# Weight streaming of the expert pass: adjacent weight pieces reloaded by one double-width DMA, with the matching buffer layout and load counts

A Trainium2 kernel in raw Bass, reviewed for correctness before it was run.

## The reference

~~~python
import jax, jax.numpy as jnp
from jax import lax
import numpy as np
D_MODEL = 1024
BATCH = 1
SEQ = 512
DEPTH = 1
GRID_W = 64
D_CONV = 512
CONV_K = 31
NA_HEADS = 8
NA_HEAD_DIM = 64
D_NA = NA_HEADS * NA_HEAD_DIM
D_IN = 2 * D_CONV + 3 * D_NA
D_MIX = D_CONV + D_NA
WIN_H = 8
WIN_W = 16
QB = WIN_W
KBW = 2 * WIN_W
N_COL_BLOCKS = GRID_W // QB
N_EXPERTS = 32
TOP_K = 4
D_FF = D_MODEL
SWIGLU_LIMIT = 7.0
SWIGLU_ALPHA = 1.702
MOE_BLOCK = 128
EPS = 1e-5
kernel_name = "hybrid_conformer_conv_natten2d_moe_encoder"
def rmsnorm(x, g):
    xf = x.astype(jnp.float32)
    y = xf * lax.rsqrt(jnp.mean(xf * xf, axis=-1, keepdims=True) + EPS) * g.astype(jnp.float32)
    return y.astype(x.dtype)
def conformer_conv(a, g, conv_w, conv_b, ln_g, ln_b):
    u = a * jax.nn.sigmoid(g)
    u = lax.conv_general_dilated(
        u, conv_w[:, None, :].astype(u.dtype), window_strides=(1,),
        padding=[(CONV_K // 2, CONV_K // 2)],
        dimension_numbers=("NWC", "WIO", "NWC"),
        feature_group_count=D_CONV) + conv_b
    uf = u.astype(jnp.float32)
    mu = jnp.mean(uf, axis=-1, keepdims=True)
    var = jnp.mean(jnp.square(uf - mu), axis=-1, keepdims=True)
    un = (uf - mu) * lax.rsqrt(var + EPS) * ln_g.astype(jnp.float32) + ln_b.astype(jnp.float32)
    return jax.nn.silu(un).astype(a.dtype)
def neighbourhood_attention(q, k, v, rpb):
    B, S, H, Dh = q.shape
    rows = S // GRID_W
    kh = min(WIN_H, rows)
    scale = Dh ** -0.5
    qg = q.reshape(B, rows, N_COL_BLOCKS, QB, H, Dh)
    kg = k.reshape(B, rows, GRID_W, H, Dh)
    vg = v.reshape(B, rows, GRID_W, H, Dh)
    col = jnp.arange(GRID_W, dtype=jnp.int32).reshape(N_COL_BLOCKS, QB)
    c0 = jnp.clip(col - WIN_W // 2, 0, GRID_W - WIN_W)
    blk_start = jnp.clip(jnp.arange(N_COL_BLOCKS, dtype=jnp.int32) * QB - WIN_W // 2, 0, GRID_W - KBW)
    key_col = blk_start[:, None] + jnp.arange(KBW, dtype=jnp.int32)[None, :]
    col_valid = (key_col[:, None, :] >= c0[:, :, None]) & (key_col[:, None, :] < c0[:, :, None] + WIN_W)
    dcol_idx = jnp.clip(key_col[:, None, :] - col[:, :, None], -(WIN_W - 1), WIN_W - 1) + (WIN_W - 1)
    valid = col_valid[None, :, None, :, None, :]
    def row_fn(args):
        i, q_row = args
        r0 = jnp.clip(i - kh // 2, 0, rows - kh)
        k_slab = lax.dynamic_slice_in_dim(kg, r0, kh, axis=1)
        v_slab = lax.dynamic_slice_in_dim(vg, r0, kh, axis=1)
        k_blk = k_slab[:, :, key_col]
        v_blk = v_slab[:, :, key_col]
        s = jnp.einsum("bnqhd,brnkhd->bnhqrk", q_row, k_blk,
                       preferred_element_type=jnp.float32) * scale
        drow_idx = r0 + jnp.arange(kh, dtype=jnp.int32) - i + (WIN_H - 1)
        bias = rpb[:, drow_idx[None, None, :, None], dcol_idx[:, :, None, :]]
        s = s + jnp.moveaxis(bias, 0, 1)[None].astype(jnp.float32)
        s = jnp.where(valid, s, jnp.float32(-1e30))
        p = jax.nn.softmax(s.reshape(B, N_COL_BLOCKS, H, QB, kh * KBW), axis=-1)
        p = p.reshape(B, N_COL_BLOCKS, H, QB, kh, KBW).astype(v.dtype)
        return jnp.einsum("bnhqrk,brnkhd->bnqhd", p, v_blk)
    out = lax.map(row_fn, (jnp.arange(rows, dtype=jnp.int32), jnp.moveaxis(qg, 1, 0)))
    return jnp.moveaxis(out, 0, 1).reshape(B, S, H * Dh)
def mixer(xn, w_in, b_in, conv_w, conv_b, ln_g, ln_b, rpb, w_out, b_out):
    B, S, _ = xn.shape
    proj = jnp.einsum("bsd,de->bse", xn, w_in) + b_in
    glu_a, glu_g, q, k, v = jnp.split(
        proj, [D_CONV, 2 * D_CONV, 2 * D_CONV + D_NA, 2 * D_CONV + 2 * D_NA], axis=-1)
    conv_out = conformer_conv(glu_a, glu_g, conv_w, conv_b, ln_g, ln_b)
    na_out = neighbourhood_attention(q.reshape(B, S, NA_HEADS, NA_HEAD_DIM),
                                     k.reshape(B, S, NA_HEADS, NA_HEAD_DIM),
                                     v.reshape(B, S, NA_HEADS, NA_HEAD_DIM), rpb)
    mixed = jnp.concatenate([conv_out, na_out], axis=-1)
    return jnp.einsum("bse,ed->bsd", mixed, w_out) + b_out
def moe(xn, w_router, b_router, w_gate, b_gate, w_up, b_up, w_down, b_down):
    B, S, D = xn.shape
    T = B * S
    xt = xn.reshape(T, D)
    logits = (xt @ w_router + b_router).astype(jnp.float32)
    top_vals, top_idx = lax.top_k(logits, TOP_K)
    gates = jax.nn.softmax(top_vals, axis=-1)
    tk = T * TOP_K
    exp_flat = top_idx.reshape(tk)
    tok_flat = jnp.arange(tk, dtype=jnp.int32) // TOP_K
    gate_flat = gates.reshape(tk)
    order = jnp.argsort(exp_flat)
    s_exp, s_tok, s_gate = exp_flat[order], tok_flat[order], gate_flat[order]
    sizes = jnp.bincount(exp_flat, length=N_EXPERTS).astype(jnp.int32)
    offsets = jnp.cumsum(sizes) - sizes
    padded = (sizes + MOE_BLOCK - 1) // MOE_BLOCK * MOE_BLOCK
    pad_ends = jnp.cumsum(padded)
    pad_offsets = pad_ends - padded
    dest = pad_offsets[s_exp] + jnp.arange(tk, dtype=jnp.int32) - offsets[s_exp]
    cap = tk + N_EXPERTS * MOE_BLOCK
    n_blocks = cap // MOE_BLOCK
    tok_pad = jnp.zeros((cap,), jnp.int32).at[dest].set(s_tok)
    gate_pad = jnp.zeros((cap,), jnp.float32).at[dest].set(s_gate)
    blk_exp = jnp.minimum(
        jnp.searchsorted(pad_ends, jnp.arange(n_blocks, dtype=jnp.int32) * MOE_BLOCK, side="right"),
        N_EXPERTS - 1).astype(jnp.int32)
    x_blocks = xt[tok_pad].reshape(n_blocks, MOE_BLOCK, D)
    def expert_block(args):
        xb, e = args
        gt = jnp.minimum(xb @ w_gate[e] + b_gate[e], SWIGLU_LIMIT)
        up = jnp.clip(xb @ w_up[e] + b_up[e], -SWIGLU_LIMIT, SWIGLU_LIMIT)
        hdn = (up + 1.0) * (gt * jax.nn.sigmoid(SWIGLU_ALPHA * gt))
        return hdn @ w_down[e] + b_down[e]
    y = lax.map(expert_block, (x_blocks, blk_exp)).reshape(cap, D)
    y = y * gate_pad[:, None].astype(y.dtype)
    out = jax.ops.segment_sum(y, tok_pad, num_segments=T)
    return out.reshape(B, S, D)
def setup_inputs(seed: int = 0) -> dict:
    key = jax.random.key(seed)
    ks = jax.random.split(key, 22)
    def nrm(k, shape, scale):
        return jax.random.normal(k, shape, jnp.float32) * scale
    return {
        "x": nrm(ks[0], (BATCH, SEQ, D_MODEL), 1.0),
        "g_mix": 1.0 + nrm(ks[1], (DEPTH, D_MODEL), 0.02),
        "w_in": nrm(ks[2], (DEPTH, D_MODEL, D_IN), D_MODEL ** -0.5),
        "b_in": nrm(ks[3], (DEPTH, D_IN), 0.01),
        "conv_w": nrm(ks[4], (DEPTH, CONV_K, D_CONV), CONV_K ** -0.5),
        "conv_b": nrm(ks[5], (DEPTH, D_CONV), 0.01),
        "ln_g": 1.0 + nrm(ks[6], (DEPTH, D_CONV), 0.02),
        "ln_b": nrm(ks[7], (DEPTH, D_CONV), 0.01),
        "rpb": nrm(ks[8], (DEPTH, NA_HEADS, 2 * WIN_H - 1, 2 * WIN_W - 1), 0.02),
        "w_out": nrm(ks[9], (DEPTH, D_MIX, D_MODEL), D_MIX ** -0.5),
        "b_out": nrm(ks[10], (DEPTH, D_MODEL), 0.01),
        "g_ffn": 1.0 + nrm(ks[11], (DEPTH, D_MODEL), 0.02),
        "w_router": nrm(ks[12], (DEPTH, D_MODEL, N_EXPERTS), D_MODEL ** -0.5),
        "b_router": nrm(ks[13], (DEPTH, N_EXPERTS), 0.01),
        "w_gate": nrm(ks[14], (DEPTH, N_EXPERTS, D_MODEL, D_FF), D_MODEL ** -0.5),
        "b_gate": nrm(ks[15], (DEPTH, N_EXPERTS, D_FF), 0.01),
        "w_up": nrm(ks[16], (DEPTH, N_EXPERTS, D_MODEL, D_FF), D_MODEL ** -0.5),
        "b_up": nrm(ks[17], (DEPTH, N_EXPERTS, D_FF), 0.01),
        "w_down": nrm(ks[18], (DEPTH, N_EXPERTS, D_FF, D_MODEL), D_FF ** -0.5),
        "b_down": nrm(ks[19], (DEPTH, N_EXPERTS, D_MODEL), 0.01),
        "g_final": 1.0 + nrm(ks[20], (D_MODEL,), 0.02),
    }
def reference(x, g_mix, w_in, b_in, conv_w, conv_b, ln_g, ln_b, rpb, w_out, b_out,
              g_ffn, w_router, b_router, w_gate, b_gate, w_up, b_up, w_down, b_down, g_final):
    h = x
    for l in range(DEPTH):
        xn = rmsnorm(h, g_mix[l])
        h = h + mixer(xn, w_in[l], b_in[l], conv_w[l], conv_b[l], ln_g[l], ln_b[l],
                      rpb[l], w_out[l], b_out[l])
        xn = rmsnorm(h, g_ffn[l])
        h = h + moe(xn, w_router[l], b_router[l], w_gate[l], b_gate[l], w_up[l], b_up[l],
                    w_down[l], b_down[l])
    return rmsnorm(h, g_final)
_drawn_inputs = setup_inputs
def setup_inputs(seed=0):
    import zlib
    import numpy as np
    out = dict(_drawn_inputs(seed))
    spreads = {}
    factors = {'ln_b': 4.794,
     'rpb': 4.608,
     'b_gate': 8.0,
     'b_up': 8.0,
     'b_down': 8.0,
     'g_final': 8.702,
     'b_in': 2.667}
    for name, (base, spread) in spreads.items():
        noise = np.random.default_rng([zlib.crc32(name.encode()), seed]).standard_normal(out[name].shape)
        drawn = base * np.exp(spread * noise) if base else spread * noise
        out[name] = __import__('jax').numpy.asarray(drawn.astype(out[name].dtype))
    for name, factor in factors.items():
        out[name] = (out[name] * factor).astype(out[name].dtype)
    return out
~~~

## The kernel before

This version passed the check below.

Parts that the change does not touch are left out, as marked.

~~~python
import numpy as np
import concourse.bass as bass
from concourse import mybir
from contextlib import ExitStack
F32 = mybir.dt.float32
F32R = mybir.dt.float32r
BF16 = mybir.dt.bfloat16
I32 = mybir.dt.int32
U32 = mybir.dt.uint32
ALU = mybir.AluOpType
ACT = mybir.ActivationFunctionType
AX = mybir.AxisListType
P = 128
SEQ, D_MODEL = 512, 1024
GRID_W, N_ROWS = 64, 8
QB = 16
NQ = GRID_W // QB
D_CONV, CONV_K = 512, 31
PAD = CONV_K // 2
HEADS, HEAD_DIM = 8, 64
WIN_H, WIN_W = 8, 16
N_EXPERTS, TOP_K, D_FF = 32, 4, 1024
EPS = 1e-5
SWIGLU_LIMIT, SWIGLU_ALPHA = 7.0, 1.702
NEG = 1e30
KD = D_MODEL // P
CC = D_CONV // P
HALF = D_MODEL // 2
RPB_H, RPB_W = 2 * WIN_H - 1, 2 * WIN_W - 1
RPB_PITCH = 64
RUN = WIN_H * RPB_PITCH
CAP = 128
SMALL = CAP // 2
NO_TOKEN = 2 * SEQ
EXTRA = (SEQ - 1) // CAP
MAX_OVERFLOW = (SEQ * TOP_K - 1) // CAP
N_BLOCKS = N_EXPERTS + MAX_OVERFLOW
LATE = N_EXPERTS - 2
COLS = N_BLOCKS + 2 - N_BLOCKS % 2
NJ = NQ * TOP_K
UNITS = 7
PIECES, PIECE = 12, 2048
KPP = PIECE // D_MODEL
HIGH_RING = 4
AHEAD = HIGH_RING - 1
GATE, UP, DOWN = 0, 4, 8
RAW = D_MODEL
SILU_TOP = float(SWIGLU_ALPHA * SWIGLU_LIMIT / (1.0 + np.exp(-SWIGLU_ALPHA * SWIGLU_LIMIT)))
TAIL = 8 + PIECES * (N_EXPERTS - 1)
EXTRA_BASE = PIECES * N_EXPERTS
def encoder_kernel(nc, x, g_mix, w_in, b_in, conv_w, conv_b, ln_g, ln_b, rpb, w_out, b_out,
                   g_ffn, w_router, b_router, w_gate, b_gate, w_up, b_up, w_down, b_down,
                   g_final, out):
    ctx = ExitStack()
    with ctx:
        def sem(name):
            return ctx.enter_context(nc.semaphore(name))
        rpb_pad = nc.dram_tensor("rpb_pad", [QB, HEADS * RPB_H + 1, RPB_PITCH], F32, kind="Internal").ap()
        xn2_rows = nc.dram_tensor("xn2_rows", [SEQ, D_MODEL], F32, kind="Internal").ap()
        y_rows = nc.dram_tensor("y_rows", [N_BLOCKS * CAP, D_MODEL], F32, kind="Internal").ap()
        free = [-(-nc.sbuf_base // 64) * 64]
        def area(name, shape, dt=F32):
            at = free[0]
            size = int(np.prod(shape[1:])) * (2 if dt == BF16 else 4)
            free[0] = at + -(-size // 128) * 128 if name == "area_u" else at + -(-size // 32) * 32
            return nc.alloc_sbuf_tensor_at(name, shape, dt, offset=at), at
        def sb(name, shape, dt=F32):
            return area(name, shape, dt)[0]
        def over(name, at, word, shape, dt=F32R):
            return nc.alloc_sbuf_tensor_at(name, shape, dt, offset=at + 4 * word)
        h = sb("h", [P, NQ, D_MODEL])
        ring, ring_at = area("ring", [P, UNITS, KD * HALF])
        area_a, a_at = area("area_a", [P, 4096])
        area_q, q_at = area("area_q", [P, 2048])
        area_k, k_at = area("area_k", [P, 2048])
        area_v, v_at = area("area_v", [P, 2048])
        area_u, u_at = area("area_u", [P, CC * (SEQ + 2 * PAD)])
        area_m, m_at = area("area_m", [P, 4096])
        area_t, t_at = area("area_t", [P, HEADS * 384])
        w_high = over("w_high", ring_at, 0, [P, HIGH_RING, PIECE])
        piece_at = [(ring_at, i * PIECE) for i in (10, 11, 9, 8, 4, 5, 6, 7, 12, 13)] + [(u_at, 0), (a_at, 2048)]
        w_raw = [over(f"w_raw{i}", *piece_at[i], [P, PIECE], F32) for i in range(PIECES)]
        w_low = [over(f"w_low{i}", *piece_at[i], [P, PIECE]) for i in range(PIECES)]
        bias_gu = over("bias_gu", v_at, 1024, [P, D_MODEL])
        bias_d = over("bias_d", a_at, 1024, [P, D_MODEL])
        xT_high = over("xT_high", k_at, 0, [P, 2, 4 * CAP])
        xT_low = over("xT_low", k_at, 1024, [P, 2, 4 * CAP])
        x0T_high = over("x0T_high", m_at, 1024, [P, 2, 4 * CAP])
        x0T_low = over("x0T_low", m_at, 2048, [P, 2, 4 * CAP])
        hT_high = over("hT_high", m_at, 2048, [P, 2, 4 * CAP])
        hT_low = over("hT_low", m_at, 3072, [P, 2, 4 * CAP])
        xS = over("xS", k_at, 0, [P, KD, 2, SMALL])
        hS = over("hS", m_at, 2048, [P, KD, 2, SMALL])
        bias_u = over("bias_u", t_at, 1024, [P, D_MODEL])
        fold_d = over("fold_d", m_at, 1024, [SMALL, D_MODEL])
        gate_rows = over("gate_rows", q_at, 512, [P, NQ, P])
        gate_cols = over("gate_cols", v_at, 128, [P, NQ, P])
        gate_high = over("gate_high", q_at, 384, [P, NJ])
        gate_low = over("gate_low", q_at, 400, [P, NJ])
        late_1h = over("late_1h", *piece_at[DOWN], [P, 2, NQ, P])
        late_high = [over("late_high0", m_at, 1024, [P, D_MODEL]), over("late_high1", q_at, 0, [P, D_MODEL])]
        late_low = [over("late_low0", m_at, 2048, [P, D_MODEL]), over("late_low1", q_at, 1024, [P, D_MODEL])]
        pos_1h = over("pos_1h", t_at, 0, [P, NJ, CAP])
        blk_1h = over("blk_1h", t_at, NJ * CAP, [P, NJ, COLS + 4])
        iota_i = over("iota_i", m_at, 1024, [P, 384], I32)
        iota_u = area_m[:, 1408:1792]
        before = area_m[:, 1792:1920]
        def unit(s):
            return ring[:, s, :].rearrange("p (k f) -> p k f", k=KD)
        xnT_high = over("xnT_high", a_at, 0, [P, KD, SEQ])
        xnT_low = over("xnT_low", ring_at, 6 * 4096, [P, KD, SEQ])
        glu_high = over("glu_high", ring_at, 0, [P, 4, KD, P])
        q0_high = over("q0_high", v_at, 1024, [P, KD, P])
        q_high = over("q_high", ring_at, 1 * 4096, [P, 4, KD, P])
        k_high = over("k_high", ring_at, 2 * 4096, [P, 4, KD, P])
        v_high = over("v_high", ring_at, 3 * 4096, [P, KD, HALF])
        win_low = [over(f"win_low{i}", ring_at, i * 4096, [P, KD, HALF]) for i in range(1, 6)]
        wout_low = [over(f"wout_low{i}", ring_at, p * 4096, [P, KD, HALF]) for i, p in enumerate((6, 1))]
        wout_high = [over(f"wout_high{i}", ring_at, p * 4096, [P, KD, HALF]) for i, p in enumerate((2, 3))]
        conv_high = over("conv_high", m_at, 0, [P, CC, SEQ])
        conv_low = [over(f"conv_low{i}", u_at, 512 * i, [P, SEQ]) for i in range(CC)]
        attn_high = over("attn_high", ring_at, 4 * 4096, [P, 4, SEQ])
        attn_low = over("attn_low", ring_at, 2048, [P, 4, SEQ])
        groups = [(1 + i % 2, i // 2) for i in range(8)] + [(3, c) for c in range(4)] + [(4, c) for c in range(4)]
        def split_parts(g):
            if g >= 16:
                ks = slice(2 * (g - 16), 2 * (g - 16) + 2)
                return unit(5)[:, ks, :], v_high[:, ks, :], win_low[4][:, ks, :]
            place, c = groups[g]
            cols = slice(c * P, (c + 1) * P)
            high = glu_high[:, g % 4] if g < 8 else q0_high[:, :, :] if g == 8 else (q_high, k_high)[place - 3][:, c]
            return unit(place)[:, :, cols], high, win_low[place - 1][:, :, cols]
        qT = area_q[:, :].rearrange("p (k t) -> p k t", k=4)
        kT = area_k[:, :].rearrange("p (k t) -> p k t", k=4)
        v_sb = area_v[:, :].rearrange("p (n f) -> p n f", n=NQ)
        u_pad = area_u[:, :].rearrange("p (c t) -> p c t", c=CC)
        mixedT = area_m[:, 0:2048].rearrange("p (k t) -> p k t", k=CC)
        xn_tile = area_q[:, :].rearrange("p (b d) -> p b d", b=2)
        gmix_row = area_k[:, 0:1024]
        zeros = area_t[:, 2112:2112 + HALF]
# ... lines 141 to 165 left out
        ROW_BUFS, ROW_SEMS = len(row_buf), 6
# ... lines 167 to 173 left out
        cmp = area_u[:, 1024:1024 + MAX_OVERFLOW * N_EXPERTS]
        first_pos = over("first_pos", u_at, 1536, [P, NQ, CAP])
        first_tok = over("first_tok", u_at, 2048, [P, NQ, 2])
        junk_norm = [area_t[:, 0:1024], area_t[:, 1024:2048]]
        junk = area_t[:, 0:1024]
# ... lines 179 to 240 left out
        pair = [ctx.enter_context(nc.psum_tensor(f"pair{i}", [P, 1024], F32)) for i in range(4)]
# ... lines 242 to 244 left out
        wout_loaded = [sem(f"wout_loaded{i}") for i in range(2)]
        raw_piece = [sem(f"raw_piece{i}") for i in range(PIECES)]
        rows_loaded = sem("rows_loaded")
        bout_added = sem("bout_added")
# ... lines 249 to 326 left out
        low_ready = sem("low_ready")
        piece_used = sem("piece_used")
        sel_in_ready = sem("sel_in_ready")
        gate_rows_ready = sem("gate_rows_ready")
        gate_rows_turned = sem("gate_rows_turned")
        gate_cols_ready = sem("gate_cols_ready")
# ... lines 333 to 360 left out
        extra_stored = sem("extra_stored")
        rank_step = sem("rank_step")
        ranks_ready = sem("ranks_ready")
        rows_back = [sem(f"rows_back{k}") for k in range(ROW_SEMS)]
        extra_back = [sem(f"extra_back{n}") for n in range(NQ)]
        extra_added = sem("extra_added")
        combined = sem("combined")
        ss3_ready = sem("ss3_ready")
        final_ready = sem("final_ready")
        out_stored = sem("out_stored")
        def row_bcast(ap, n, offset=0):
            return bass.AP(ap.tensor, ap.offset + offset, [[0, P], [1, n]])
        def by_block(ap):
            return ap[0].rearrange("(r n c) d -> n c r d", r=N_ROWS, c=QB)
        x_blocks, out_blocks = by_block(x), by_block(out)
        win_v = w_in[0].rearrange("(k p) f -> p k f", p=P)
        wout_v = w_out[0].rearrange("(k p) f -> p k f", p=P)
        w_rows = [w[0].rearrange("e (p k) f -> e p (k f)", k=KD) for w in (w_gate, w_up, w_down)]
        def piece_src(i, e):
            return w_rows[i // 4][e, :, (i % 4) * PIECE:(i % 4 + 1) * PIECE]
        def table_of(n, hd):
            if n == 0:
                return T_edge[:, hd, 1, :]
            if n == NQ - 1:
                return T_edge[:, hd, 0, :]
            return T_mid[:, hd, :]
        KEYS = 2 * P
        OUT_BANKS = ((0, 1), (2, 3), (4, 6), (5, 7))
        PT_BANKS = (4, 6)
        ROUTE_BANKS = (4, 6, 5, 7)
        WOUT_PARTS = ((1, 2), (1, 3), (0, 2), (0, 3), (1, 0), (1, 1), (0, 0), (0, 1))
        TAP_STEPS = 18
        CENTRE_AT, SQUARE_AT, TURN_AT = 19, 20, 23
        MEAN_OF, VAR_OF = {14: 0, 15: 1, 17: 2, 18: 3}, {29: 0, 30: 1, 31: 2, 32: 3}
        next_tap, last_tap = [0] * CC, [0] * CC
        steps = [(n, hd) for n in range(NQ) for hd in range(HEADS)]
        NS = len(steps)
        def normalised_at(i, first):
            return (i - first) // HEADS if i >= first and (i - first) % HEADS == 0 and (i - first) // HEADS < NQ else None
        def turned_at(i, behind):
            at = [10, TURN_AT, 26, 34]
            return at.index(i - behind) if i - behind in at else None
        late_sum = [pair[1], pair[2], pair[3], pair[0]]
        block = ctx.enter_context(nc.Block())
        @block.sync
        def _(sp):
# ... lines 407 to 418 left out
            for pair in range(HEADS // 2):
# ... lines 420 to 426 left out
                if pair == 0:
                    sp.wait_ge(zeros_ready, 1)
                    sp.dma_start(spare, zeros[0:CAP].unsqueeze(1).to_broadcast([CAP, spare.shape[1], spare.shape[2]])).then_inc(halves_zeroed, 16)
            def load(i, e):
                sp.dma_start(w_raw[i][:, :], piece_src(i, e)).then_inc(raw_piece[i], 16)
            sp.wait_ge(proj_done, 12)
            sp.dma_start(unit(1), wout_v[:, :, HALF:]).then_inc(wout_loaded[1], 16)
            sp.wait_ge(proj_done, 20)
            sp.dma_start(unit(6), wout_v[:, :, 0:HALF]).then_inc(wout_loaded[0], 16)
            for i in range(3):
                load(i, 0)
            sp.wait_ge(zeros_ready, 2)
            sp.wait_ge(halves_zeroed, 16)
            sp.wait_ge(y_stored, 16)
            blocks = y_rows[0:LATE * CAP, :].rearrange("(p i) (j f) -> p (i j) f", p=P, f=HALF)
            sp.dma_start(blocks, zero_rows.unsqueeze(1).to_broadcast([P, blocks.shape[1], HALF])).then_inc(halves_zeroed, 16)
            sp.wait_ge(wout_done, 2 * NQ)
            for i in range(3, 7):
                load(i, 0)
            sp.wait_ge(xn2_stored, 16 * NQ)
            sp.wait_ge(xn2_transposed, 2 * NQ)
            sp.wait_ge(xg_loaded, 16)
            for i in (7, 8, 9, 11):
                load(i, 0)
            def reload(i, e, at):
                sp.wait_ge(piece_used, at + 1)
                load(i, e)
            def expert_at(b):
                return sp.value_load(order[0:1, bass.ds(b, 1)], min_val=0, max_val=N_EXPERTS - 1)
            sp.wait_ge(order_ready, 1)
            second = expert_at(1)
            for i in range(GATE, DOWN):
                if i == UP:
                    sp.wait_ge(gate_rows_ready, 1)
                    load(10, 0)
                reload(i, second, i)
            with sp.Fori(0, N_EXPERTS - 2) as j:
                e = expert_at(j + 2)
                for i in range(DOWN):
                    reload(i, e, PIECES * j + 8 + i)
                e = expert_at(j + 1)
                for i in range(DOWN, PIECES):
                    reload(i, e, PIECES * j + 8 + i)
            final = expert_at(N_EXPERTS - 1)
            for c in range(4):
                sp.wait_ge(piece_used, PIECES * (N_EXPERTS - 2) + 8 + UP + c + 1)
                sp.dma_start(w_raw[UP + c][:, :], piece_src(DOWN + c, final)).then_inc(raw_piece[UP + c], 16)
            trips = sp.value_load(n_ovf[0:1, 0:1], min_val=0, max_val=MAX_OVERFLOW)
            with sp.If(trips > 0):
                sp.wait_ge(late_added, NQ)
                with sp.Fori(0, trips) as t:
                    e = sp.value_load(ovf_exp[0:1, bass.ds(t, 1)], min_val=0, max_val=N_EXPERTS - 1)
                    for i in range(PIECES):
                        reload(i, e, EXTRA_BASE - PIECES + PIECES * t + i)
            for n in range(NQ):
                sp.wait_ge(final_ready, n + 1)
                sp.dma_start(out_blocks[n], out_tile[n]).then_inc(out_stored, 16)
            sp.wait_ge(out_stored, 16 * NQ)
        @block.gpsimd
        def _(pool):
            g = nc.gpsimd
# ... lines 488 to 537 left out
            def gather(b, first_row=0):
                if not (isinstance(b, int) and b == 0):
                    g.tensor_copy(tok_now[:, :], tok_tab[:, bass.ds(b, 1)])
                    pool.drain()
                g.indirect_dma_start(out=xg[first_row:CAP, :], out_offset=None, in_=xn2_rows,
                                     in_offset=bass.IndirectOffsetOnAxis(ap=tok_now[0:CAP - first_row, 0:1], axis=0),
                                     bounds_check=SEQ - 1, oob_is_err=False).then_inc(xg_loaded, 16)
            pool.wait_ge(table_ready, 1)
            pool.wait_ge(xn2_stored, 16 * NQ)
# ... lines 547 to 553 left out
            def expert_at(b):
                return pool.value_load(order[0:1, bass.ds(b, 1)], min_val=0, max_val=N_EXPERTS - 1)
            def gather_next(b, first_row=0):
                pool.wait_ge(xg_loaded, 16 * b)
# ... lines 558 to 566 left out
            def pool_pass(j, odd, small, stores=True):
# ... lines 568 to 570 left out
                if odd:
                    store_used(j - 1, 0)
                    pool.wait_ge(y_stored, 16 * (j + 1))
                pool.wait_ge(piece_used, PIECES * j + 8 + UP + 1)
                (select_half if small else select_in)(e)
                if stores and not odd:
# ... lines 577 to 586 left out
            e = expert_at(1)
            pool.wait_ge(piece_used, UP + 1)
            pool.wait_ge(xg_loaded, 32)
            select_half(e)
# ... lines 591 to 601 left out
            for k, (r, n) in enumerate(row_order):
# ... lines 603 to 605 left out
                elif k < ROW_BUFS:
                    pool.wait_ge(piece_used, PIECES * (N_EXPERTS - 2) + 8 + GATE + (k - 1) // 2 + 1)
                else:
                    pool.wait_ge(combined, k - ROW_BUFS + 1)
# ... lines 610 to 619 left out
            with pool.If(trips > 0):
                pool.wait_ge(late_added, NQ)
                gather_next(N_EXPERTS)
                with pool.Fori(0, trips) as t:
                    e = pool.value_load(ovf_exp[0:1, bass.ds(t, 1)], min_val=0, max_val=N_EXPERTS - 1)
                    pool.wait_ge(piece_used, EXTRA_BASE - PIECES + PIECES * t + UP + 1)
                    select_in(e)
                    gather_next(t + N_EXPERTS + 1)
# ... lines 628 to 639 left out
        def _(act):
# ... lines 641 to 712 left out
            def attn_high_part(n):
                act.wait_ge(o_transposed, n + 1)
                for c in range(4):
                    s.activation(attn_high[:, c, n * P:(n + 1) * P], bank[5][:, c * P:(c + 1) * P], ACT.Identity,
                                 bias=colT[:, 16 + c:17 + c]).then_inc(attn_high_ready, 1)
            act.wait_ge(glu_ready, 16)
# ... lines 719 to 741 left out
                    act.wait_ge(var_done, 1)
                    s.activation(ln_rs, bank[0][:, :], ACT.Sqrt, bias=eps_col[:, :]).then_inc(std_ready, 1)
            for c in range(CC):
                act.wait_ge(ln_scaled, c + 1)
                s.activation(convT_out[c].rearrange("p (n q r) -> p n r q", n=NQ, q=QB),
                             mixedT[:, c, :].rearrange("p (r n q) -> p n r q", n=NQ, q=QB), ACT.Silu, bias=colT[:, 28 + c:29 + c],
                             scale=colT[:, 24 + c:25 + c]).then_inc(silu_ready, 1)
            for c in range(CC):
                act.wait_ge(silu_ready, c + 1)
                s.copy(conv_high[:, c, :], convT_out[c]).then_inc(conv_high_ready, 1)
            act.wait_ge(pv_done, NS)
            act.dma_start(br_row, row_bcast(b_router, N_EXPERTS)).then_inc(router_loaded, 16)
            act.dma_start(wr[:, :, :], w_router[0].rearrange("(p k) e -> p k e", k=KD)).then_inc(router_loaded, 16)
            act.dma_start(gffn_row, row_bcast(g_ffn, D_MODEL)).then_inc(norm_rows_loaded, 16)
            act.wait_ge(o_ready, NQ)
            for i, mat in enumerate((b_up, b_up, b_gate, b_gate)):
                act.dma_start(bias_stage[32 * i:32 * i + 32, :], mat[0]).then_inc(bias_rows_loaded, 16)
            def high_part(i, b, at, raw=0):
                act.wait_ge(raw_piece[i], 16 * (b + 1))
                if not (isinstance(at, int) and at < HIGH_RING):
                    act.wait_ge(piece_used, at - AHEAD)
                s.copy(w_high[:, i % HIGH_RING, raw:], w_raw[i][:, raw:]).then_inc(high_ready, 1)
            act.wait_ge(s_ready, NS)
            high_part(0, 0, 0)
            act.wait_ge(bias_rows_loaded, 64)
            s.activation(bias_gu[0:64, :], bias_stage[0:64, :], ACT.Identity, bias=one_col[0:64, :]).then_inc(bias_high, 1)
            s.copy(bias_gu[64:128, :], bias_stage[64:128, :]).then_inc(bias_high, 1)
            def square2(n):
                act.wait_ge(h_ready, 2 * n + 2)
                if n:
                    act.wait_ge(ss2_ready, n)
                s.activation(junk, h[:, n, :], ACT.Square, accum_out=ss[:, NQ + n:NQ + n + 1]).then_inc(ss2_ready, 1)
            def xn2_out(n):
                act.wait_ge(xn2_ready, n + 1)
                act.dma_start(xn2_rows[n * P:(n + 1) * P, :], xn2[:, n, :]).then_inc(xn2_stored, 16)
            def xn2T_half(n):
                act.wait_ge(xn2_transposed, 2 * n + 2)
                s.copy(xn2T[n // 2][:, n % 2, 4:8, :],
                       bank[2 * (n % 2) + 1][:, :].rearrange("p (k t) -> p k t", k=4)).then_inc(xn2T_act, 1)
            act.wait_ge(attn_projected, NQ)
            high_part(1, 0, 1)
            square2(0)
            square2(1)
            xn2_out(0)
            xn2T_half(0)
            square2(2)
            xn2_out(1)
            xn2T_half(1)
            square2(3)
            xn2_out(2)
            xn2T_half(2)
            act.wait_ge(wout_done, 2 * NQ)
            high_part(2, 0, 2)
            xn2_out(3)
            xn2T_half(3)
            def high_last(c, at):
                act.wait_ge(raw_piece[UP + c], 16 * (N_EXPERTS + 1))
                act.wait_ge(piece_used, at - AHEAD)
                s.copy(w_high[:, (DOWN + c) % HIGH_RING, :], w_raw[UP + c][:, :]).then_inc(high_ready, 1)
            def high_extra(i, t, at):
                act.wait_ge(raw_piece[i], 16 * (t + N_EXPERTS + (1, 2, 0)[i // 4]))
                act.wait_ge(piece_used, at - AHEAD)
                s.copy(w_high[:, i % HIGH_RING, :], w_raw[i][:, :]).then_inc(high_ready, 1)
            act.wait_ge(logits_done, NQ)
            for n in range(NQ):
                act.wait_ge(top_ready, n + 1)
                s.mul(gate_neg[:, n:n + 1], top_val[:, n, 0:1], -1.0).then_inc(gate_exp, 1)
                act.wait_ge(gate_exp, 2 * n + 1)
                s.activation(gates[:, n, :], top_val[:, n, 0:TOP_K], ACT.Exp, bias=gate_neg[:, n:n + 1],
                             accum_out=gate_sum[:, n:n + 1]).then_inc(gate_exp, 1)
            act.wait_ge(xn2_stored, 16 * NQ)
            act.wait_ge(xn2_transposed, 2 * NQ)
            for i in range(4):
                act.dma_start(down_stage[32 * i:32 * i + 32, :], b_down[0]).then_inc(bias_rows_loaded, 16)
            act.wait_ge(bias_rows_loaded, 128)
            s.copy(bias_d[:, :], down_stage).then_inc(bias_high, 1)
            def rows_out(b, at, unstored=0):
                act.wait_ge(y_stored, 16 * (LATE + 1 if unstored else b + 1))
                act.wait_ge(piece_used, at)
                s.copy(y_sb[0:CAP, :], pair[2][0:CAP, :]).then_inc(y_ready, 1)
                if unstored:
                    act.wait_ge(y_ready, b + 1 - unstored)
                    act.dma_start(y_rows[bass.ds(b * CAP, CAP), :], y_sb[0:CAP, :]).then_inc(extra_stored, 16)
                    act.wait_ge(extra_stored, 16 * (b + 1 - N_EXPERTS))
            def rows_out_small(b, count):
                act.wait_ge(folded, count)
                s.copy(y_sb[SMALL:CAP, :], pair[2][SMALL:CAP, :]).then_inc(y_ready, 1)
            def fold_copy(to, of, at):
                act.wait_ge(piece_used, at)
                s.copy(to, of[0:SMALL, :]).then_inc(fold_copied, 1)
            def late_high_part(i, at, of):
                act.wait_ge(piece_used, at)
                s.activation(late_high[i][:, :], of[:, :], ACT.Identity, scale=row_gate[:, i:i + 1]).then_inc(late_high_ready, 1)
            def silu(b, at):
                act.wait_ge(piece_used, at)
                if not (isinstance(b, int) and b == 0):
                    act.wait_ge(h_tok_ready, b)
                s.activation(g_silu, pair[0][0:CAP, :], ACT.Silu, scale=SWIGLU_ALPHA).then_inc(silu_done, 1)
            def silu_small(b, count):
                act.wait_ge(folded, count)
                s.activation(g_silu[SMALL:, :], pair[0][SMALL:CAP, :], ACT.Silu, scale=SWIGLU_ALPHA).then_inc(silu_done, 1)
            def turned():
                return pair[3][:, :].rearrange("p (b t) -> p b t", b=2)[:, :, 0:4 * CAP]
            def turned_small():
                return pair[3][:, :].rearrange("p (k t) -> p k t", k=KD)[:, :, SMALL:CAP]
            def hS_part(b):
                act.wait_ge(h_transposed, b + 1)
# ... lines 849 to 858 left out
            def act_even(j, h, last=False):
                base = PIECES * j + 8
                for i in range(PIECES):
# ... lines 862 to 869 left out
                    else:
                        high_last(i + AHEAD - PIECES, base + i + AHEAD)
                    if i == 0 and not (isinstance(j, int) and j == 0):
                        act.wait_ge(y_stored, 16 * j)
                        fold_copy(fold_d[:, :], pair[2], base)
                    if i == 2:
                        hT_high_part(j)
                    if last and i == UP:
                        silu(j + 1, base + UP)
                    if not last and i == UP:
                        if isinstance(j, int) and j == 0:
                            act.wait_ge(up_bias_moved, 16)
                        fold_copy(bias_gu[0:SMALL, :], pair[0], base + UP)
                    if i == UP and not (isinstance(j, int) and j == 0):
                        rows_out_small(j - 1, 3 * h)
                    if not last and i == UP + 2:
                        act.wait_ge(h_tok_ready, j + 1)
                        silu_small(j + 1, 3 * h + 1)
# ... lines 888 to 890 left out
            def act_odd(j, turn_small=True):
                base = PIECES * j + 8
                for i in range(PIECES):
# ... lines 894 to 901 left out
                    if i == 2:
                        hS_part(j)
                    if i == UP:
                        silu(j + 1, base + UP)
                    if i == DOWN:
                        (xS_part if turn_small else xT_high_part)(j + 2)
            xT_high_part(0, x0T_high)
            for i in range(DOWN):
                at = i + AHEAD
                high_part(at % DOWN, at // DOWN, at, RAW if at == DOWN else 0)
                if i == 3:
                    act.wait_ge(table_done, 2)
                    act.dma_start(bias_u[SMALL:, :].bitcast(F32), bias_gu[0:SMALL, :].bitcast(F32)).then_inc(up_bias_moved, 16)
                if i == UP:
                    silu(0, UP)
                if i == DOWN - 1:
                    xS_part(1)
# ... lines 919 to 933 left out
            with act.If(trips > 0):
                act.wait_ge(late_added, NQ)
                xT_high_part(N_EXPERTS)
                with act.Fori(0, trips) as t:
                    base, b = PIECES * t + EXTRA_BASE, t + N_EXPERTS
                    for i in range(DOWN):
                        high_extra(i, t, base + i)
                    silu(b, base + UP)
                    for i in range(DOWN, PIECES):
                        high_extra(i, t, base + i)
# ... lines 944 to 956 left out
        def _(dve):
# ... lines 958 to 967 left out
            v.tensor_scalar(win_lo[:, 1:2], c_flt[:, 0:1], WIN_W / 2, float(QB), ALU.add, ALU.max)
            v.tensor_scalar(win_lo[:, 2:3], c_flt[:, 0:1], WIN_W / 2, float(QB), ALU.add, ALU.min).then_inc(mask_step, 3)
            dve.wait_ge(mask_step, 6)
            v.tensor_scalar(is_expert[:, :], iota_f[:, 0:N_EXPERTS], c_flt[:, 1:2], None, ALU.is_equal)
# ... lines 972 to 1016 left out
            def tap(c):
# ... lines 1018 to 1027 left out
                next_tap[c], last_tap[c] = k + 1, taps_made[0]
            def taps(count, known=CC):
                for _ in range(count):
                    left = [c for c in range(known) if next_tap[c] < CONV_K]
# ... lines 1032 to 1082 left out
            def attn_low_part(n):
                tokens = slice(n * P, (n + 1) * P)
                dve.wait_ge(attn_high_ready, 4 * (n + 1))
                for c in range(4):
                    v.scalar_tensor_tensor(attn_low[:, c, tokens], bank[5][:, c * P:(c + 1) * P], colT[:, 16 + c:17 + c],
                                           attn_high[:, c, tokens].bitcast(F32), ALU.add, ALU.subtract).then_inc(attn_low_ready, 1)
            def wout_low_part(p):
                half, c = WOUT_PARTS[p]
# ... lines 1091 to 1105 left out
            WOUT_AT = {24: 0, 26: 1, 28: 2, 30: 3}
# ... lines 1107 to 1147 left out
            def top(n):
                dve.wait_ge(logits_done, n + 1)
                v.tensor_tensor(logits[:, n, :], bank[ROUTE_BANKS[n]][:, 0:N_EXPERTS], br_row, ALU.add).then_inc(logits_ready, 1)
                dve.wait_ge(logits_ready, n + 1)
                v.max(top_val[:, n, :], logits[:, n, :]).then_inc(top_ready, 1)
                dve.wait_ge(top_ready, n + 1)
                v.max_index(top_idx[:, n, :], top_val[:, n, :], logits[:, n, :]).then_inc(route_step, 1)
# ... lines 1155 to 1300 left out
            def list_overflow():
                dve.wait_ge(gate_rows_ready, 1)
                v.tensor_scalar(first_slot[:, :], blk[:, :], float(CAP), None, ALU.mult)
                v.tensor_copy(pos_i[:, :], pos[:, :]).then_inc(slot_ready, 1)
                v.tensor_copy(n_ovf[:, :], cum[0:1, cur, 2 * N_EXPERTS - 1:]).then_inc(overflow_ready, 1)
                then(v.tensor_tensor(seen, wide(iota_f[0:1, 0:MAX_OVERFLOW], N_EXPERTS), across(cum[0:1, cur, N_EXPERTS:], MAX_OVERFLOW), ALU.is_ge))
                then(v.tensor_reduce(ovf_exp_f[:, :], seen, AX.X, ALU.add))
                v.tensor_scalar(ovf_exp[:, :], ovf_exp_f[:, :], N_EXPERTS - 1.0, None, ALU.min).then_inc(overflow_ready, 1)
            def split_down_bias():
                dve.wait_ge(bias_high, 3)
                v.tensor_tensor(bias_d[32:64, :], down_stage[32:64, :], bias_d[32:64, :].bitcast(F32),
                                ALU.subtract).then_inc(bias_split, 1)
            def dense_gates():
# ... lines 1314 to 1321 left out
                v.tensor_tensor(gate_rows[:, :, 64:96], gate_row, gate_rows[:, :, 0:32].bitcast(F32),
                                ALU.subtract).then_inc(gate_rows_ready, 1)
            def hT_low_part(b, high=hT_high, low=hT_low):
                dve.wait_ge(hT_high_ready, b + 1)
                v.scalar_tensor_tensor(low[:, :, :], turned(), 1.0 / SWIGLU_ALPHA, high[:, :, :].bitcast(F32),
                                       ALU.mult, ALU.subtract).then_inc(hT_low_ready, 1)
            def limit_up(b, at):
                dve.wait_ge(piece_used, at)
                v.tensor_scalar(u_lim, pair[1][0:CAP, :], SWIGLU_LIMIT + 1.0, 1.0 - SWIGLU_LIMIT,
                                ALU.min, ALU.max).then_inc(u_limited, 1)
            def hidden(b):
                dve.wait_ge(u_limited, b + 1)
                dve.wait_ge(silu_done, b + 1)
                if not (isinstance(b, int) and b == 0):
                    dve.wait_ge(h_transposed, b)
                v.scalar_tensor_tensor(h_tok, g_silu, SILU_TOP, u_lim, ALU.min, ALU.mult).then_inc(h_tok_ready, 1)
            def turned_small():
                return pair[3][:, :].rearrange("p (k t) -> p k t", k=KD)[:, :, SMALL:CAP]
# ... lines 1340 to 1342 left out
            def hS_low_part(b):
                dve.wait_ge(hT_high_ready, b + 1)
                v.scalar_tensor_tensor(hS[:, :, 0, :], turned_small(), 1.0 / SWIGLU_ALPHA, hS[:, :, 1, :].bitcast(F32),
                                       ALU.mult, ALU.subtract).then_inc(hT_low_ready, 1)
            def limit_up_small(b, count):
                dve.wait_ge(folded, count)
                v.tensor_scalar(u_lim[SMALL:, :], pair[1][SMALL:CAP, :], SWIGLU_LIMIT + 1.0, 1.0 - SWIGLU_LIMIT,
                                ALU.min, ALU.max).then_inc(u_limited, 1)
            def hidden_small(b):
                dve.wait_ge(u_limited, b + 1)
                dve.wait_ge(silu_done, b + 1)
                dve.wait_ge(h_transposed, b)
                v.scalar_tensor_tensor(h_tok[SMALL:, :], g_silu[SMALL:, :], SILU_TOP, u_lim[SMALL:, :],
                                       ALU.min, ALU.mult).then_inc(h_tok_ready, 1)
            def dve_odd(j, turn_small=True):
                base = PIECES * j + 8
# ... lines 1359 to 1450 left out
            def late_columns():
                dve.wait_ge(late_rows_known, 5 + NQ)
                dve.wait_ge(piece_used, TAIL - PIECES + DOWN + 1)
                v.tensor_tensor(late_1h[:, :, :, :].rearrange("p b n t -> p (b n) t"), across(iota_f[:, :], 2 * NQ),
                                wide(row_tile.rearrange("p b n -> p (b n)"), P), ALU.is_equal).then_inc(late_1h_ready, 1)
# ... lines 1456 to 1463 left out
            ROW_AT = {0: 0, 4: 1, 6: 2, 7: 3, DOWN + 2: 4}
            dve_even(0, 0)
            def dve_pairs(first, end):
                with dve.Fori(first, end) as jj:
                    dve_odd(2 * jj + 1)
# ... lines 1469 to 1530 left out
        def _(pe):
# ... lines 1532 to 1741 left out
            def piece(i, at, high, low, to, opens=False):
                pe.wait_ge(low_ready, at + 1)
                for kk in range(KPP):
                    k = KPP * (i % 4) + kk
                    tok_high, tok_low = (m[:, k // 4, (k % 4) * CAP:(k % 4 + 1) * CAP] for m in (high, low))
                    for half in range(2):
# ... lines 1748 to 1751 left out
                        last = t.matmul(to[half], tok_low, hi, start=False, stop=(k == KD - 1))
                last.then_inc(piece_used, 1)
            def piece_small(i, at, both, to, opens=False):
                pe.wait_ge(low_ready, at + 1)
                for kk in range(KPP):
                    k = KPP * (i % 4) + kk
                    rows = both[:, k, :, :].rearrange("p a t -> p (a t)")
                    for half in range(2):
# ... lines 1760 to 1764 left out
                        last = t.matmul(to[half], rows, w_low[i][:, cols], start=False, stop=(k == KD - 1))
                last.then_inc(piece_used, 1)
            def fold(rows, to, count):
                pe.wait_ge(fold_copied, count)
                for half in range(2):
                    last = t.matmul(to[half], shift_sel[0:rows.shape[0], :], rows[:, half * HALF:(half + 1) * HALF], start=False, stop=True,
                                    skip_group_check=True)
                last.then_inc(folded, 1)
            def turn_gates():
                pe.wait_ge(gate_rows_ready, 1)
                for n in range(NQ):
                    last = t.transpose(bank[4][:, n * P:(n + 1) * P], gate_rows[:, n, :].bitcast(F32), ident[:, :])
# ... lines 1777 to 1780 left out
            G_TO, U_TO, D_TO = ([bank[i][0:CAP, :], bank[i + 1][0:CAP, :]] for i in (0, 2, 4))
# ... lines 1782 to 1910 left out
_INS = ['x', 'g_mix', 'w_in', 'b_in', 'conv_w', 'conv_b', 'ln_g', 'ln_b', 'rpb', 'w_out', 'b_out', 'g_ffn',
        'w_router', 'b_router', 'w_gate', 'b_gate', 'w_up', 'b_up', 'w_down', 'b_down', 'g_final']
def kernel(**inputs):
# ... lines 1914 to 1919 left out
    for name in _INS:
        a = _np.ascontiguousarray(inputs[name])
        arrays[f"in_{name}"] = a
        args.append(nc.dram_tensor(f"in_{name}", a.shape, _mybir.dt.from_np(a.dtype), kind="ExternalInput").ap())
    args.append(nc.dram_tensor("out_0", (1, SEQ, D_MODEL), F32, kind="ExternalOutput").ap())
# ... lines 1925 to 1928 left out
~~~

## The change

The expert weights are streamed in twelve 2048-word pieces per expert, each by its own DMA. This version fetches pieces 0 to 9 two at a time after the first expert, so each transfer carries 2 MiB and fewer DMAs are issued. Pieces 2 and 3 swap places so that every pair is contiguous, and `attn_high` moves with them. The ScalarE waits on odd pieces use the even partner's semaphore, and the tail and overflow counts are adjusted.

~~~diff
--- before.py
+++ after.py
@@ -39,8 +39,9 @@
 COLS = N_BLOCKS + 2 - N_BLOCKS % 2
 NJ = NQ * TOP_K
 UNITS = 7
 PIECES, PIECE = 12, 2048
+PAIRED = 10
 KPP = PIECE // D_MODEL
 HIGH_RING = 4
 AHEAD = HIGH_RING - 1
 GATE, UP, DOWN = 0, 4, 8
@@ -77,10 +78,11 @@
         area_u, u_at = area("area_u", [P, CC * (SEQ + 2 * PAD)])
         area_m, m_at = area("area_m", [P, 4096])
         area_t, t_at = area("area_t", [P, HEADS * 384])
         w_high = over("w_high", ring_at, 0, [P, HIGH_RING, PIECE])
-        piece_at = [(ring_at, i * PIECE) for i in (10, 11, 9, 8, 4, 5, 6, 7, 12, 13)] + [(u_at, 0), (a_at, 2048)]
+        piece_at = [(ring_at, i * PIECE) for i in (10, 11, 8, 9, 4, 5, 6, 7, 12, 13)] + [(u_at, 0), (a_at, 2048)]
         w_raw = [over(f"w_raw{i}", *piece_at[i], [P, PIECE], F32) for i in range(PIECES)]
+        w_pair = [over(f"w_pair{i}", *piece_at[i], [P, 2 * PIECE], F32) for i in range(0, PAIRED, 2)]
         w_low = [over(f"w_low{i}", *piece_at[i], [P, PIECE]) for i in range(PIECES)]
         bias_gu = over("bias_gu", v_at, 1024, [P, D_MODEL])
         bias_d = over("bias_d", a_at, 1024, [P, D_MODEL])
         xT_high = over("xT_high", k_at, 0, [P, 2, 4 * CAP])
@@ -118,9 +120,9 @@
         wout_low = [over(f"wout_low{i}", ring_at, p * 4096, [P, KD, HALF]) for i, p in enumerate((6, 1))]
         wout_high = [over(f"wout_high{i}", ring_at, p * 4096, [P, KD, HALF]) for i, p in enumerate((2, 3))]
         conv_high = over("conv_high", m_at, 0, [P, CC, SEQ])
         conv_low = [over(f"conv_low{i}", u_at, 512 * i, [P, SEQ]) for i in range(CC)]
-        attn_high = over("attn_high", ring_at, 4 * 4096, [P, 4, SEQ])
+        attn_high = over("attn_high", ring_at, 4 * 4096 + 2048, [P, 4, SEQ])
         attn_low = over("attn_low", ring_at, 2048, [P, 4, SEQ])
         groups = [(1 + i % 2, i // 2) for i in range(8)] + [(3, c) for c in range(4)] + [(4, c) for c in range(4)]
         def split_parts(g):
             if g >= 16:
@@ -375,10 +377,12 @@
         x_blocks, out_blocks = by_block(x), by_block(out)
         win_v = w_in[0].rearrange("(k p) f -> p k f", p=P)
         wout_v = w_out[0].rearrange("(k p) f -> p k f", p=P)
         w_rows = [w[0].rearrange("e (p k) f -> e p (k f)", k=KD) for w in (w_gate, w_up, w_down)]
-        def piece_src(i, e):
-            return w_rows[i // 4][e, :, (i % 4) * PIECE:(i % 4 + 1) * PIECE]
+        def piece_src(i, e, count=1):
+            return w_rows[i // 4][e, :, (i % 4) * PIECE:(i % 4 + count) * PIECE]
+        def paired_behind(i):
+            return i < PAIRED and i % 2 == 1
         def table_of(n, hd):
             if n == 0:
                 return T_edge[:, hd, 1, :]
             if n == NQ - 1:
@@ -450,24 +454,29 @@
                 load(i, 0)
             def reload(i, e, at):
                 sp.wait_ge(piece_used, at + 1)
                 load(i, e)
+            def reload_pair(i, e, at):
+                sp.wait_ge(piece_used, at + 2)
+                sp.dma_start(w_pair[i // 2][:, :], piece_src(i, e, 2)).then_inc(raw_piece[i], 16)
+            def reload_matrices(first, end, e, at):
+                for i in range(first, min(end, PAIRED), 2):
+                    reload_pair(i, e, at + i)
+                for i in range(max(first, PAIRED), end):
+                    reload(i, e, at + i)
             def expert_at(b):
                 return sp.value_load(order[0:1, bass.ds(b, 1)], min_val=0, max_val=N_EXPERTS - 1)
             sp.wait_ge(order_ready, 1)
             second = expert_at(1)
-            for i in range(GATE, DOWN):
-                if i == UP:
-                    sp.wait_ge(gate_rows_ready, 1)
-                    load(10, 0)
-                reload(i, second, i)
+            reload_matrices(GATE, UP, second, 0)
+            sp.wait_ge(gate_rows_ready, 1)
+            load(10, 0)
+            reload_matrices(UP, DOWN, second, 0)
             with sp.Fori(0, N_EXPERTS - 2) as j:
                 e = expert_at(j + 2)
-                for i in range(DOWN):
-                    reload(i, e, PIECES * j + 8 + i)
+                reload_matrices(GATE, DOWN, e, PIECES * j + 8)
                 e = expert_at(j + 1)
-                for i in range(DOWN, PIECES):
-                    reload(i, e, PIECES * j + 8 + i)
+                reload_matrices(DOWN, PIECES, e, PIECES * j + 8)
             final = expert_at(N_EXPERTS - 1)
             for c in range(4):
                 sp.wait_ge(piece_used, PIECES * (N_EXPERTS - 2) + 8 + UP + c + 1)
                 sp.dma_start(w_raw[UP + c][:, :], piece_src(DOWN + c, final)).then_inc(raw_piece[UP + c], 16)
@@ -756,9 +765,12 @@
             act.wait_ge(o_ready, NQ)
             for i, mat in enumerate((b_up, b_up, b_gate, b_gate)):
                 act.dma_start(bias_stage[32 * i:32 * i + 32, :], mat[0]).then_inc(bias_rows_loaded, 16)
             def high_part(i, b, at, raw=0):
-                act.wait_ge(raw_piece[i], 16 * (b + 1))
+                if paired_behind(i) and not (isinstance(b, int) and b == 0):
+                    act.wait_ge(raw_piece[i - 1], 16 * (b + 1))
+                else:
+                    act.wait_ge(raw_piece[i], 16 * (b + 1))
                 if not (isinstance(at, int) and at < HIGH_RING):
                     act.wait_ge(piece_used, at - AHEAD)
                 s.copy(w_high[:, i % HIGH_RING, raw:], w_raw[i][:, raw:]).then_inc(high_ready, 1)
             act.wait_ge(s_ready, NS)
@@ -794,13 +806,14 @@
             high_part(2, 0, 2)
             xn2_out(3)
             xn2T_half(3)
             def high_last(c, at):
-                act.wait_ge(raw_piece[UP + c], 16 * (N_EXPERTS + 1))
+                act.wait_ge(raw_piece[UP + c], 16 * (2 if paired_behind(UP + c) else N_EXPERTS + 1))
                 act.wait_ge(piece_used, at - AHEAD)
                 s.copy(w_high[:, (DOWN + c) % HIGH_RING, :], w_raw[UP + c][:, :]).then_inc(high_ready, 1)
             def high_extra(i, t, at):
-                act.wait_ge(raw_piece[i], 16 * (t + N_EXPERTS + (1, 2, 0)[i // 4]))
+                loads = (1, 2, 1)[i // 4] if paired_behind(i) else N_EXPERTS + (1, 2, 0)[i // 4] - 1
+                act.wait_ge(raw_piece[i], 16 * (t + 1 + loads))
                 act.wait_ge(piece_used, at - AHEAD)
                 s.copy(w_high[:, i % HIGH_RING, :], w_raw[i][:, :]).then_inc(high_ready, 1)
             act.wait_ge(logits_done, NQ)
             for n in range(NQ):
~~~

## The check

The check is the build for the chip, then a run in the instruction-level simulator with its race detector on. The run must end, and the outputs must be finite and agree with the reference within bounds. The ways it can end:

A. it passes
B. a data race: two accesses to the same memory (SBUF, PSUM or DRAM) that nothing orders, a PSUM bank conflict among them
C. a semaphore race: a wait that different increments can meet, or an increment or clear that is not ordered with a wait and can change what the wait sees
D. deadlock or hang: instructions wait on each other for ever, whether the build finds the cycle, the simulator stops, or the run times out
E. NaN or inf turns up in an output or on the way
F. wrong values: finite, but they differ from the reference by more than the check allows
G. a read of memory that was never written or still holds another tile's data, or an access out of bounds
H. the build refuses the kernel: no space, an operand or instruction that the hardware rules do not allow, or a check of the builder such as low-precision accumulation
I. the chip stops the program with an error

## The review, before the run

**Geometry.** `piece_at` is now ring slots 10, 11, 8, 9, 4, 5, 6, 7, 12, 13. The pairs start at slots 10, 8, 4, 6 and 12, and each covers its own two pieces. The last pair ends at 14 × 2048 = 28672 words, exactly `UNITS` × 4096. `w_pair[i // 2]` for i = 0, 2, 4, 6, 8 selects entries 0 to 4. `piece_src(i, e, 2)` takes columns 0:4096 or 4096:8192 of one matrix, so no pair straddles two matrices. The shapes agree and both sides are F32.

**`attn_high` against the early loads.** `for i in range(3): load(i, 0)` runs after `proj_done` reaches 20 and now writes slot 8 for piece 2. `attn_high` occupies all of slot 9, which piece 3 fills only after `sp.wait_ge(wout_done, 2 * NQ)`. Its DVE reader `attn_low_part` and the projection matmuls come before that. This mirrors the old arrangement. ScalarE's write to slot 9 follows `o_transposed`, which PE issues after the k projection that used unit 4.

**Overwrite of a piece in use.** `reload_pair` waits for `piece_used >= at + 2`, so the odd piece has been multiplied as well. PE raises `piece_used` after `low_ready`, which follows the in-place low split and the high copy. No reader or writer of either half is outstanding. The first reload waits for 2, 4, 6 and 8. In the loop the waits are base + 2, 4, 6, 8 and 10, then base + 11 and 12 for the single pieces 10 and 11.

**Counts of `raw_piece`.**
- Even gate pieces get 1 + 1 + 30 = 32 loads. Even up pieces get one more from the final down load, 33. Piece 8 gets 1 + 30 = 31, and so do 10 and 11.
- Odd pieces 1, 3 and 9 get one load. Pieces 5 and 7 get two, the first and the final one.
- `high_part` takes a paired odd piece's own semaphore only when `b` is the Python integer 0, which is the single first load. Otherwise it waits for `raw_piece[i - 1]` at 16(b + 1).
- At position 9, piece 1 of the second expert waits for `raw_piece[0]` at 32, which `reload_pair(0, …)` delivers. For the down pair of expert j, piece 8 has had j + 1 loads.
- `high_last` waits for 33 × 16 on pieces 4 and 6 and 2 × 16 on pieces 5 and 7. Both match.
- `high_extra` starts from 32, 33, 31 for even or unpaired pieces and 1, 2, 1 for odd ones. These equal the totals before the first overflow trip, and each trip adds one single load to every piece.

**Semaphore reuse.** The next pair load on an even semaphore is issued only after both pieces are used, hence after both pieces' waits for the previous loads. Two DMAs never share a semaphore in flight.

**Hang.** ScalarE runs three positions ahead, while a piece returns 8 or more positions later. Delaying an even reload by one position therefore closes no cycle. `load(10, 0)` still sits behind `gate_rows_ready`, between the gate and up reloads. The range in `reload_matrices` gives 0,2 / 4,6 / 0,2,4,6 / 8 then 10,11, so nothing is dropped or loaded twice.

**Tail.** `late_1h` follows `piece_at[DOWN]`, and its wait of 377 means piece 8 of the last pass is used. The final pair reload is for loop trip 29, so no later pair overwrites it. Overflow reloads stay single and begin after `late_added`.

**DMA limits and numerics.** A pair is 128 rows of 16 KiB contiguous, far from the per-engine descriptor limit that the Trainium skill's page "DMA: Bandwidth & Descriptors" gives. The arithmetic and its order are unchanged.

**Least trusted place.** The definition of `row_buf` is not shown. Pool refills those buffers by gate piece number, `GATE + (k - 1) // 2 + 1`. If they name ring slots directly rather than through `w_raw` or `piece_at`, the swap of slots 8 and 9 would leave a buffer guarded by the wrong piece. An unseen temporary in slot 8 between the projections and the first `attn_high` write would be a similar risk. The visible neighbours go through `piece_at`, and `attn_high` was moved along with the swap, so both are unlikely.

Chances: A 87%, B 5%, C 1%, D 3%, E 0.5%, F 2%, G 0.5%, H 0.5%, I 0.5%.

Forecast: A.

## The result

The version read memory that it had not written, or went out of bounds.

~~~text
RuntimeError: Attempt to read data for sbuf tensor w_raw0_59 (id: 16) accessed memory that's potentially conflicting with
  - w_pair0_71 (line 71, 
~~~

## The repair

A later version passed the same check. Against the failing version:

~~~diff
--- before.py
+++ after.py
@@ -74,20 +74,21 @@
         area_a, a_at = area("area_a", [P, 4096])
         area_q, q_at = area("area_q", [P, 2048])
         area_k, k_at = area("area_k", [P, 2048])
         area_v, v_at = area("area_v", [P, 2048])
         area_u, u_at = area("area_u", [P, CC * (SEQ + 2 * PAD)])
         area_m, m_at = area("area_m", [P, 4096])
         area_t, t_at = area("area_t", [P, HEADS * 384])
         w_high = over("w_high", ring_at, 0, [P, HIGH_RING, PIECE])
         piece_at = [(ring_at, i * PIECE) for i in (10, 11, 8, 9, 4, 5, 6, 7, 12, 13)] + [(u_at, 0), (a_at, 2048)]
-        w_raw = [over(f"w_raw{i}", *piece_at[i], [P, PIECE], F32) for i in range(PIECES)]
         w_pair = [over(f"w_pair{i}", *piece_at[i], [P, 2 * PIECE], F32) for i in range(0, PAIRED, 2)]
+        w_raw = [w_pair[i // 2][:, (i % 2) * PIECE:(i % 2 + 1) * PIECE] for i in range(PAIRED)]
+        w_raw += [over(f"w_raw{i}", *piece_at[i], [P, PIECE], F32)[:, :] for i in range(PAIRED, PIECES)]
         w_low = [over(f"w_low{i}", *piece_at[i], [P, PIECE]) for i in range(PIECES)]
         bias_gu = over("bias_gu", v_at, 1024, [P, D_MODEL])
         bias_d = over("bias_d", a_at, 1024, [P, D_MODEL])
         xT_high = over("xT_high", k_at, 0, [P, 2, 4 * CAP])
         xT_low = over("xT_low", k_at, 1024, [P, 2, 4 * CAP])
         x0T_high = over("x0T_high", m_at, 1024, [P, 2, 4 * CAP])
         x0T_low = over("x0T_low", m_at, 2048, [P, 2, 4 * CAP])
         hT_high = over("hT_high", m_at, 2048, [P, 2, 4 * CAP])
         hT_low = over("hT_low", m_at, 3072, [P, 2, 4 * CAP])
~~~

## Why

**The fault.** The change adds a second tensor over the raw weight bytes: the pair reload writes them through the new one, and ScalarE still reads them through the old one. `over` calls `nc.alloc_sbuf_tensor_at`, so each call makes a separate tensor at a chosen offset. `w_raw = [over(f"w_raw{i}", ...` and `w_pair = [over(f"w_pair{i}", ...` therefore define distinct tensors. `w_pair0` starts at ring slot 10 and is 4096 words wide, so it covers `w_raw0` (slot 10) and `w_raw1` (slot 11).

The first load of piece 0 goes through `w_raw[0]` in `load(i, 0)`, and its reader in the lines shown, `high_part(0, 0, 0)`, uses `w_raw[0]` too. Before the expert loop, `reload_matrices(GATE, UP, second, 0)` calls `reload_pair(0, second, 0)`. This waits for `piece_used` to reach 2 and then writes `w_pair[i // 2][:, :]`. After that write, and until another tensor is written there, the simulator counts slots 10 and 11 as data of `w_pair0`.

ScalarE still reads through the old name. In its first loop, i = 5 gives at = 8, so the call is `high_part(0, 1, 8, RAW)`. It waits for `raw_piece[0]` at 32, which the first load and the pair load supply. It then runs `s.copy(w_high[:, i % HIGH_RING, raw:], w_raw[i][:, raw:])`. The bytes were written and the semaphore orders the two. But the read names `w_raw0` where the last write named `w_pair0`, and the message fits this: a read for `w_raw0_59` met memory "potentially conflicting" with `w_pair0_71`.

**Why the version before passed.** There too `w_raw`, `w_low` and many other tensors overlay one another. Each reload wrote `w_raw[i]` and `high_part` read `w_raw[i]`, so this read used the name of the last write. Under the check's rule a write through another name takes the bytes over, while a ScalarE read of SBUF like this one, through a name other than the last writer's, is refused.

**The repair.** One line removes the fault: `w_raw = [w_pair[i // 2][:, (i % 2) * PIECE:(i % 2 + 1) * PIECE] for i in range(PAIRED)]`. Pieces 0 to 9 become views of the pair tensors. For each pair, single loads, pair loads and reads through `w_raw` now all belong to one tensor. The addresses are the same: because of the swap to 8, 9, slot `piece_at[i]` is half `i % 2` of pair `i // 2`.

The `w_pair` line moves up only because `w_raw` now refers to it. The added `w_raw +=` line keeps pieces 10 and 11 as separate tensors, since they have no pair. Its `[:, :]` only makes them access patterns like the other entries.

No address, semaphore, wait or count changes. The values that would reach ScalarE were the right bytes in the right order, so the repair corrects the ownership that the check enforces, not a movement of data. It does so properly: the reader now names the tensor that was written, and the check is not switched off.

**Not settled.** The message is cut off and does not name the reading instruction. `high_part(0, 1, 8, RAW)` is the first such read in the lines shown; the split that writes `w_low` is left out and may read `w_raw0` earlier. The repaired version passed with the load counts untouched, which clears them for the paths that run took. Whether any overflow trip ran is not shown.

## On a chip

Most likely only the checker objects. The skill's SBUF page says that an engine operand is a start address with steps and counts, so a tensor name does not reach the chip; in the code both names give the same addresses and `raw_piece` orders the DMA before the copy. No chip run is shown.

## The review in hindsight

What the review states under Geometry is right: it compared slots, widths and dtypes, and they agree. What is missing is a step: it did not ask which tensor each access names, and G was left at 0.5%.

Printed lines show the mismatch. `over` allocates a new tensor at every call, `w_raw` and `w_pair` are two such lists, `reload_pair` writes `w_pair[i // 2][:, :]`, and `high_part` reads `w_raw[i][:, raw:]`. Writing down writer name and reader name for piece 0 of the second expert gives `w_pair0` and `w_raw0`. The simulator refuses an SBUF read like this copy when the bytes belong to another tensor, so the answer follows without a run.

The load counts, the pair geometry and the order of reuse were worked through, and the passing repair left all of them as they were. The "least trusted place", `row_buf` and the swapped slots, was not where the run failed, and the repair keeps the swap.

## What to carry to other kernels

When a change adds a second tensor over memory that already has one, list for each access the name that last wrote the bytes and the name that reads them. In this simulator a correct address and a correct semaphore are not enough for an ordinary engine read of SBUF like this copy: the read must go through the tensor that last wrote those bytes. To move two adjacent buffers with one DMA, allocate the wide tensor once and make the narrow ones slices of it, as the passing version does; the addresses, waits and load counts still need their own check.
